# A change to a kernel

A Trainium2 kernel in raw Bass. Each change is traced through the code before it is run; then its result is given, and at the end why.

## The inputs

From the reference program:

~~~python
D_MODEL = 1024
BATCH = 1
SEQ = 256
DEPTH = 2
DEC_BATCH = 8
DEC_SEQ = 8
PAST_LEN = 256
PAGE_SIZE = 128
N_EVEN = (DEPTH + 1) // 2
N_ODD = DEPTH // 2
MOBA_HEADS = 8
MOBA_HEAD_DIM = 64
MOBA_BLOCK = 256
MOBA_TOPK = 3
QUERY_BLOCK = 128
ROPE_THETA = 10000.0
HG_HEADS = 4
HG_DK = 128
HG_DV = 128
HG_CHUNK = 64
LRU_WIDTH = D_MODEL
LRU_HEADS = 4
LRU_BLOCK = LRU_WIDTH // LRU_HEADS
CONV_WIDTH = 4
LRU_C = 8.0
N_GROUPS = 4
EXPERTS_PER_GROUP = 4
N_EXPERTS = N_GROUPS * EXPERTS_PER_GROUP
EXPERT_TOPK = 2
EXPERT_FF = D_MODEL // 2
NORM_EPS = 1e-6
MOBA_WIDTH = MOBA_HEADS * MOBA_HEAD_DIM
HG_KEY_WIDTH = HG_HEADS * HG_DK
HG_VAL_WIDTH = HG_HEADS * HG_DV
EVEN_SPLITS = (MOBA_WIDTH, 2 * MOBA_WIDTH, 3 * MOBA_WIDTH,
               3 * MOBA_WIDTH + HG_KEY_WIDTH,
               3 * MOBA_WIDTH + 2 * HG_KEY_WIDTH,
               3 * MOBA_WIDTH + 2 * HG_KEY_WIDTH + HG_VAL_WIDTH)
EVEN_IN_WIDTH = 3 * MOBA_WIDTH + 2 * HG_KEY_WIDTH + 2 * HG_VAL_WIDTH
~~~

The reference program's inputs, by name, type and shape:

~~~text
x_prompt: float32 [1, 256, 1024]
x_sample: float32 [8, 8, 1024]
c_prompt: float32 [1, 1024]
c_sample: float32 [8, 1024]
cache_k: float32 [1, 20, 128, 8, 64]
cache_v: float32 [1, 20, 128, 8, 64]
state_hgrn: float32 [1, 8, 4, 128, 128]
state_conv: float32 [1, 8, 3, 1024]
state_lru: float32 [1, 8, 1024]
page_table: int32 [8, 2]
ada_w: float32 [2, 1024, 6144]
ada_b: float32 [2, 6144]
norm_mix: float32 [2, 1024]
norm_ffn: float32 [2, 1024]
norm_final: float32 [1024]
w_in_even: float32 [1, 1024, 3584]
w_out_even: float32 [1, 1024, 1024]
hg_lower_bounds: float32 [2, 512]
hg_norm_w: float32 [1, 128]
w_in_odd: float32 [1, 1024, 2048]
conv_w: float32 [1, 4, 1024]
conv_b: float32 [1, 1024]
lru_wa: float32 [1, 4, 256, 256]
lru_ba: float32 [1, 1024]
lru_wx: float32 [1, 4, 256, 256]
lru_bx: float32 [1, 1024]
lru_lambda: float32 [1, 1024]
w_out_odd: float32 [1, 1024, 1024]
router_group_w: float32 [2, 1024, 4]
router_group_b: float32 [2, 4]
router_expert_w: float32 [2, 1024, 16]
router_expert_b: float32 [2, 16]
moe_w1: float32 [2, 16, 1024, 512]
moe_w3: float32 [2, 16, 1024, 512]
moe_w2: float32 [2, 16, 512, 1024]
~~~

## The kernel

This version passes the check below. Parts that the changes do not touch are left out, as marked.

~~~python
from contextlib import ExitStack
import numpy as np
import concourse.bass as bass
from concourse import mybir
P = 128
D = 1024
DT = D // P
NP_TOK, NS_SEQ, S_LEN = 256, 8, 8
NS_TOK = NS_SEQ * S_LEN
T = NP_TOK + NS_TOK
NSEQ = 1 + NS_SEQ
TT = 3
TROWS = (128, 128, 64)
HEADS, DH = 8, 64
PAIRS = HEADS // 2
HG = 4
CH = 8
NCHUNK = T // CH
PAGE = 128
PAST_PAGES = 2
GROUPS, EPG = 4, 4
NE = GROUPS * EPG
FF = 512
FT = FF // P
CONV = 4
N_PHYS = 20
EPS = 1e-6
SCALE = DH ** -0.5
FAR = -1e30
WIN = 72
SLOTS = 128
NOWHERE = 1000.0
PIECE = 4096
RING = 4
ADA_PIECES = 12
ADA_LAGS = 2
ADA_BESIDE = (1, 1, 1, 1, 1, 1, 0, 0, 0, 0)
ADA_HEADS = ADA_PIECES - ADA_LAGS - sum(ADA_BESIDE)
AT_ADA = 0
AT_EVEN = ADA_PIECES
AT_ADA1 = AT_EVEN + 4
AT_QKV = AT_ADA1 + ADA_PIECES - ADA_HEADS
AT_ADA_LATE = AT_QKV + 3
AT_EVEN_OUT = AT_ADA_LATE + ADA_HEADS
AT_MOE = (AT_EVEN_OUT + 2, AT_EVEN_OUT + 2 + 3 * NE + 7)
AT_ODD = AT_MOE[0] + 3 * NE
AT_LRU = AT_ODD + 4
AT_ODD_OUT = AT_LRU + 1
N_PIECES = AT_MOE[1] + 3 * NE
W1, W3, W2 = (0, 2, 5, 8), (1, 4, 7, 10), (3, 6, 9, 11)
assert AT_ODD_OUT + 2 == AT_MOE[1] and N_PIECES % RING == 0 and ADA_PIECES % RING == 0
C_ADAB = 0
C_NMIX = C_ADAB + 96
C_NFFN = C_NMIX + 16
C_NFIN = C_NFFN + 16
C_LB = C_NFIN + 8
C_HGW = C_LB + 8
C_CONVW = C_HGW + 1
C_CONVB = C_CONVW + 32
C_BA = C_CONVB + 8
C_BX = C_BA + 8
C_LAM = C_BX + 8
N_COLS = C_LAM + 8
K_ID = 0
K_COS = K_ID + P
K_SIN = K_COS + TT * DH
K_MP = K_SIN + TT * DH
K_MS = K_MP + 384
K_CM = K_MS + 256
K_RANK = K_CM + 4
K_EPS = K_RANK + 4
K_TRI = K_EPS + 1
K_IOTA = K_TRI + P
K_SGN = K_IOTA + P
K_OFF = K_SGN + NE
N_CONST = K_OFF + NE
ALU = mybir.AluOpType
ACT = mybir.ActivationFunctionType
F32 = mybir.dt.float32
BF16 = mybir.dt.bfloat16
AX = mybir.AxisListType.X
class Chain:
    def __init__(self, eng, sem):
        self.eng, self.sem, self.n, self.it, self.per = eng, sem, 0, None, 0
    def enter(self, it, per):
        self.it, self.per, self.start = it, per, self.n
    def leave(self, trips):
        assert self.n - self.start == self.per, (self.n - self.start, self.per)
        self.n, self.it = self.start + self.per * trips, None
    def __call__(self, ins):
        ins.then_inc(self.sem, 1)
        self.n += 1
        self.eng.wait_ge(self.sem, self.n if self.it is None else self.it * self.per + self.n)
def build(nc, I, O):
    ctx = ExitStack()
    with ctx:
        sems = {}
        def sem(name):
            if name not in sems:
                sems[name] = ctx.enter_context(nc.semaphore(name))
            return sems[name]
        def sb(name, *shape, dt=F32):
            return ctx.enter_context(nc.sbuf_tensor(name, list(shape), dt))
# ... lines 104 to 121 left out
        SCR = 24064
        scr = sb("scr", P, SCR)
        banks = ctx.enter_context(nc.psum_tensor("banks", [P, 8, 512], F32))
        ps = [banks[:, b, :] for b in range(8)]
        sadd = sb("sadd", P, 2, NS_TOK)
        def carve(at, *shape):
            n = int(np.prod(shape))
            assert at + n <= SCR, (at, n)
            v = scr[:, at:at + n]
            if len(shape) == 1:
                return v
            names = "abcd"[:len(shape)]
            return v.rearrange(f"p ({' '.join(names)}) -> p {' '.join(names)}",
                               **{c: s for c, s in zip(names, shape)})
        ident = const[:, K_ID:K_ID + P]
        B = HG * T
# ... lines 138 to 147 left out
        S_END = carve(12 * B, NSEQ, HG, P)
        S_ST = carve(12 * B + NSEQ * 512, 8, HG, P)
# ... lines 150 to 156 left out
        QX = carve(7168, PAIRS, NS_SEQ, 64)
        KV = [carve(at, 2, 2, 512) for at in (9216, 11264, 12 * B, 12 * B + 2048)]
# ... lines 159 to 161 left out
        assert 14912 <= 12 * B
        rt1 = carve(12 * B + NSEQ * 512, 512)
        rt2 = carve(12 * B + NSEQ * 512 + 512, 512)
        mixT = tmp
        mrow0 = carve(0, 1024)[0:NSEQ].rearrange("p (b n) -> p b n", b=2)
        mrow1 = tmp[0:NSEQ, 0:4, :].rearrange("p m t -> p (m t)")[:, 0:1024].rearrange("p (b n) -> p b n", b=2)
        mrow2 = carve(12 * B + NSEQ * 512 + 1024, 1024)[0:NSEQ].rearrange("p (b n) -> p b n", b=2)
        def mrow(j):
            return (mrow0 if j < ADA_PIECES else mrow1 if j < 2 * ADA_PIECES - ADA_HEADS else mrow2)[:, j % 2, :]
        def ada_bank(j):
            return (j % 2, 2) if j < ADA_PIECES else (4, 5) if j < 2 * ADA_PIECES - ADA_HEADS else (6, 7)
        gT = carve(0, DT, T)
        recP = carve(2560, DT, NP_TOK + 3)
        recS = carve(4632, DT, NS_SEQ, S_LEN + 3)
        hist = carve(21120, DT, NS_SEQ, 3)
        xc = carve(5336, DT, T)
        rT = carve(7896, DT, T)
        iT = carve(10456, DT, T)
        aT = carve(13016, DT, T)
        t1 = carve(15576, DT, T)
        hs = carve(18136, DT, T)
        lsp = carve(20696, 6, DT)
        lru0 = carve(20760, DT, NS_SEQ)
        ends = carve(20824, DT, NSEQ)
        cst = carve(20900, DT, NSEQ, 3)
        lg = carve(0, TT, 20)
        rt = carve(64, TT, 96)
        comb = carve(352, TT, NE + 4)
        slot = carve(412, TT, NE + 4)
        sel = carve(472, TT, NE)
        fits = carve(520, 16)
        yacc = carve(4840, DT, T)
        cdiag = carve(600, TT, P)
        cb = carve(1000, 2, T)
        sig = carve(1640, 2, T)
        act = carve(2280, 2, FT, T)
        pick = carve(600, TT * 4 * WIN // 2).bitcast(BF16)\
            .rearrange("p (t e n) -> p t e n", t=TT, e=4)
        spread = carve(1464, 2, TT, SLOTS)
        now = carve(2232, 2, TT, 4)
        back = carve(2256, T)
        sg = carve(2576, 2, FT, WIN)
        utok = carve(7400, TT, D)
        uparts = carve(15848, 3 * TT * D // 2).bitcast(BF16).rearrange("p (i t n) -> p i t n", i=3, t=TT)
        acts = carve(10472, 4, FT, SLOTS)
        xe = carve(12520, DT, 4, WIN)
        ye = carve(14824, 2, 512)
        def shift(s):
            l, w = s // 2, s % 2
            return mods[:, l, 24 * w:24 * w + 8, :]
        def gate(s):
            l, w = s // 2, s % 2
            return mods[:, l, 24 * w + 16:24 * w + 24, :]
        block = ctx.enter_context(nc.Block())
        @block.sync
        def _(sp):
            for s in range(RING):
                sp.dma_start(ring[s][:, :], I["w"][s, :, :]).then_inc(sem(f"piece_in{s}"), 16)
            with sp.Fori(1, N_PIECES // RING) as r:
                for s in range(RING):
                    sp.wait_ge(sem(f"piece_used{s}"), r)
                    sp.dma_start(ring[s][:, :], I["w"][r * RING + s, :, :]).then_inc(sem(f"piece_in{s}"), 16)
        @block.gpsimd
        def _(pool):
            pool.dma_start(pages[:, :], I["pages"]).then_inc(sem("pages_in"), 16)
            pool.memset(ones[:, :], 1.0).then_inc(sem("ones_ready"), 1)
            pool.wait_ge(sem("hgrn_done"), 1)
            pool.dma_start(O["hgrn"], S_END).then_inc(sem("hgrn_stored"), 16)
            pool.wait_ge(sem("pages_in"), 16)
            for b in range(NS_SEQ):
                if b == 2:
                    pool.wait_ge(sem("hgrn_stored"), 16)
                if b >= 4:
                    pool.wait_ge(sem("spv_used"), b - 3)
                for g in range(PAST_PAGES):
                    pg = pool.value_load(pages[0:1, 2 * b + g:2 * b + g + 1], min_val=0, max_val=N_PHYS - 1)
                    for i, src in enumerate((I["kT"], I["v"])):
                        pool.dma_start(KV[b % 4][:, i, g, :], src[bass.ds(pg, 1), :, :].rearrange("o p n -> p (o n)"))\
                            .then_inc(sem(f"past_in{b % 4}"), 16)
                if b == 3:
                    for n, (name, src) in enumerate((("k", ktk), ("v", vtok))):
                        pool.wait_ge(sem("qkv_ev"), 6 + 3 * n)
                        pool.dma_start(O[name][0:256, :].rearrange("(t p) n -> p t n", p=P), src[:, 0:2, :])\
                            .then_inc(sem("kv_stored"), 16)
                        pool.dma_start(O[name][256:T, :], src[0:64, 2, :]).then_inc(sem("kv_stored"), 16)
            def zero(l):
                pool.wait_ge(sem("u_ready"), 2 * l + 2)
                pool.memset(yacc, 0.0).then_inc(sem("zeroed"), 1)
                pool.memset(acts, 0.0).then_inc(sem("zeroed"), 1)
            psteps = Chain(pool, sem("pool_step"))
            def split(l):
                for t, r in enumerate(TROWS):
                    u = utok[0:r, t, :]
                    pool.wait_ge(sem("utok_ev"), 6 * l + 2 * t + 2)
                    psteps(pool.tensor_tensor(u, u, uparts[0:r, 0, t, :], ALU.subtract))
                    psteps(pool.tensor_copy(uparts[0:r, 1, t, :], u))
                    psteps(pool.tensor_tensor(u, u, uparts[0:r, 1, t, :], ALU.subtract))
                    pool.tensor_copy(uparts[0:r, 2, t, :], u).then_inc(sem("utok_split"), 1)
            pool.wait_ge(sem("kv_stored"), 64)
            zero(0)
            split(0)
            pool.wait_ge(sem("h_ready"), 2)
            pool.dma_start(hist, I["convT"]).then_inc(sem("hist_in"), 16)
            pool.dma_start(lru0, I["lruT"]).then_inc(sem("hist_in"), 16)
            pool.wait_ge(sem("ends_ready"), 1)
            pool.dma_start(O["lruT"], ends).then_inc(sem("ends_stored"), 16)
            pool.dma_start(O["convT"], cst).then_inc(sem("ends_stored"), 16)
            zero(1)
            split(1)
            pool.wait_ge(sem("hgrn_stored"), 16)
            pool.wait_ge(sem("ends_stored"), 32)
        @block.scalar
        def _(e):
            def loads(*which):
                for name, dst in which:
                    e.dma_start(dst, I[name]).then_inc(sem(f"{name}_in"), 16)
            loads(("cT", cT[:, :, :]), ("const", const[:, :]), ("cols", cols[:, :]), ("xT", hT[:, :, :]))
            def norm(n):
                if n == 0:
                    e.wait_ge(sem("xT_in"), 16)
                    e.wait_ge(sem("const_in"), 16)
                else:
                    e.wait_ge(sem("h_ready"), n)
                for c in range(2):
                    e.activation(tmp[:, 4 * c:4 * c + 4, :], hT[:, 4 * c:4 * c + 4, :], ACT.Square)\
                        .then_inc(sem("sq_ready"), 1)
                e.wait_ge(sem("sumsq_ready"), n + 1)
                e.activation(stat[:, 0:2], ps[7][:, 0:2], ACT.Sqrt, bias=const[:, K_EPS:K_EPS + 1], scale=1.0 / D)\
                    .then_inc(sem("rms_ready"), 1)
                e.activation(stat[0:64, 2:3], ps[7][0:64, 2:3], ACT.Sqrt, bias=const[0:64, K_EPS:K_EPS + 1],
                             scale=1.0 / D).then_inc(sem("rms_ready"), 1)
            def router(l):
                for n, (dst, src) in enumerate(((rt[:, :, 4:8], rt[:, :, 0:4]), (rt[:, :, 41:42], rt[:, :, 40:41]))):
                    e.wait_ge(sem("rexp_in"), 2 * l + n + 1)
                    e.activation(dst, src, ACT.Exp).then_inc(sem("rexp_out"), 1)
            def dense(l):
                def expert(n, it=None):
                    for f in range(FT):
                        k = n * FT + f
                        base = 0 if it is None else it * (4 * FT)
                        e.wait_ge(sem(f"h1_ps{l}"), base + k + 1)
                        if it is not None or k >= 2:
                            e.wait_ge(sem(f"h13_used{l}"), base + k - 1)
                        e.activation(sig[:, f % 2, :], ps[2 * (f % 2)][:, 0:T], ACT.Sigmoid)\
                            .then_inc(sem(f"sg_ready{l}"), 1)
# ... lines 307 to 311 left out
            def routed(l):
                def four(it=None):
                    def k(x, per):
                        return x if it is None else it * per + x
                    for d in range(DT):
                        e.wait_ge(sem(f"xe_ps{l}"), k(d + 1, DT))
                        e.copy(xe[:, d, :, :], ps[5 + d % 2][:, 0:4 * WIN].rearrange("p (e n) -> p e n", e=4))\
                            .then_inc(sem(f"xe_ev{l}"), 1)
                    for n in range(4):
                        e.wait_ge(sem(f"h1_ps{l}"), k(n + 1, 4))
                        if it is not None or n >= 2:
                            e.wait_ge(sem(f"act_in{l}"), k(n - 1, 4))
                        e.activation(sg[:, n % 2, :, :], ps[2 + n % 2][:, 0:FT * WIN].rearrange("p (f n) -> p f n", f=FT),
                                     ACT.Sigmoid).then_inc(sem(f"sg_ready{l}"), 1)
                        if n >= 2:
                            e.wait_ge(sem(f"ye_ps{l}"), k(n - 1, 2))
                            e.copy(ye[:, 1, :], ps[6][:, :]).then_inc(sem(f"ye_eva{l}"), 1)
# ... lines 329 to 331 left out
            def experts(l):
                for n in range(6):
                    t, d0 = n // 2, 512 * (n % 2)
                    e.wait_ge(sem("utok_ps"), 6 * l + n + 1)
                    e.copy(uparts[0:TROWS[t], 0, t, d0:d0 + 512], ps[n % 4][0:TROWS[t], :])
                    e.copy(utok[0:TROWS[t], t, d0:d0 + 512], ps[n % 4][0:TROWS[t], :]).then_inc(sem("utok_ev"), 1)
                router(l)
                e.wait_ge(sem("over_ready"), l + 1)
                over = e.value_load(over_i[0:1, 0:1], min_val=0, max_val=T)
                with e.If(over > 0):
                    dense(l)
                with e.Else():
                    routed(l)
            def ada_row(j, trips=None):
                k = 0 if trips is None else trips * RING
                e.wait_ge(sem("ada_ps"), k + j + 1)
                if trips is not None or j >= 2:
                    e.wait_ge(sem("ada_turned"), k + j - 1)
                e.copy(mrow(j), ps[ada_bank(j)[0]][0:NSEQ, :]).then_inc(sem("ada_row"), 1)
# ... lines 351 to 372 left out
            for h in range(HEADS):
                if 1 <= h <= ADA_HEADS:
                    ada_row(2 * ADA_PIECES - ADA_HEADS + h - 1)
                e.wait_ge(sem("pmax_ready"), h + 1)
                for q, (lo, hi) in enumerate(((0, 128), (128, 384))):
                    e.activation(sc[:, h % 2, lo:hi], sc[:, h % 2, lo:hi], ACT.Exp, bias=sm[:, h % 2, q:q + 1],
                                 accum_out=sm[:, h % 2, 4 + q:5 + q]).then_inc(sem("pexp_ready"), 1)
# ... lines 380 to 408 left out
        def _(pe):
            mm = pe.matmul
            def piece(n, rounds=None):
                v = 16 * (n // RING + 1)
                pe.wait_ge(sem(f"piece_in{n % RING}"), v if rounds is None else rounds * 16 + v)
            gone = []
            def used(n):
                gone.append(n % RING)
            def group(out, pairs, first=True, final=True):
                for i, (a, b) in enumerate(pairs):
                    last = mm(out, a, b, start=(first and i == 0), stop=(final and i == len(pairs) - 1))
                    if gone and i < len(pairs) - 1:
                        last.then_inc(sem(f"piece_used{gone.pop(0)}"), 1)
                return last
            def norm(n):
                for c in range(2):
                    pe.wait_ge(sem("sq_ready"), 2 * n + c + 1)
                for t, rows in enumerate(TROWS):
                    last = group(ps[7][0:rows, t:t + 1],
                                 [(tmp[:, k, P * t:P * t + rows], ones[:, 0:1]) for k in range(DT)])
                last.then_inc(sem("sumsq_ready"), 1)
                pe.wait_ge(sem("rdiag_ready"), n + 1)
                for t, rows in enumerate(TROWS):
                    last = mm(ps[6][:, P * t:P * t + rows], ones[0:rows, :], diag[0:rows, t, 0:rows],
                              start=True, stop=True)
                last.then_inc(sem("rstd_ready"), 1)
            def project(at, src, name, n0=0, src_tiles=DT):
                piece(at)
                for m in range(4):
                    n = n0 + m
                    if n >= 4:
                        pe.wait_ge(sem(f"{name}_ev"), n - 3)
                    last = group(ps[n % 4][:, 0:T],
                                 [(w8[at % RING][:, k, P * m:P * m + P], src[:, k, :]) for k in range(DT)])
                    last.then_inc(sem(f"{name}_ps"), 1)
                used(at)
            pe.wait_ge(sem("cT_in"), 16)
            def ada_product(j, at, trips=None):
                k = 0 if trips is None else trips * RING
                bank = ps[ada_bank(j)[0]]
                piece(at, trips)
                if j >= ADA_PIECES:
                    pe.wait_ge(sem("ada_row"), j)
                elif trips is not None or j >= 2:
                    pe.wait_ge(sem("ada_row"), k + j - 1)
                group(bank[0:NSEQ, :], [(cT[:, kk, :], w8[at % RING][:, kk, :]) for kk in range(DT)])\
                    .then_inc(sem("ada_ps"), 1)
                used(at)
            def ada_turn(j, trips=None):
                k = 0 if trips is None else trips * RING
                pe.wait_ge(sem("ada_row"), k + j + 1)
                if trips is not None or j >= 1:
                    pe.wait_ge(sem("ada_ev"), k + j)
                bank = ps[ada_bank(j)[1]]
                for m in range(4):
                    last = mm(bank[:, NSEQ * m:NSEQ * m + NSEQ], mrow(j)[:, P * m:P * m + P],
                              ident[0:NSEQ, 0:NSEQ], start=True, stop=True)
                last.then_inc(sem("ada_turned"), 1)
# ... lines 467 to 484 left out
            for d in range(CH):
                if d == 1:
                    pe.wait_ge(sem("ada_row"), ADA_PIECES + 1)
                X = (xlag, xlag2)[d % 2]
# ... lines 489 to 496 left out
            def turn(t, which=(0, 1)):
                rows = TROWS[t]
                if t == 0:
                    pe.wait_ge(sem("ktil_ready"), 1)
                for n in which:
                    src = (suf, prj[:, 8:12, :])[n]
                    if 2 * t + n >= 1:
                        pe.wait_ge(sem("turn_ev"), 2 * t + n)
                    for h in range(HG):
                        last = pe.transpose(ps[7][0:rows, P * h:P * h + P], src[:, h, P * t:P * t + rows], ident)
                    last.then_inc(sem("turn_ps"), 1)
# ... lines 508 to 522 left out
            def outputs(G):
                if G < 8:
                    pe.wait_ge(sem("chain"), 2 * G + 2)
                if G >= 1:
                    pe.wait_ge(sem("inter_ev"), G)
                for c in range(4):
                    j = 4 * G + c
                    for h in range(HG):
                        S = S_ST[:, j % 8, h, :] if G < 8 else S_END[:, j - 31, h, :]
                        last = mm(ps[6][:, 32 * h + 8 * c:32 * h + 8 * c + 8], S, prj[:, h, 8 * j:8 * j + 8],
                                  start=True, stop=True)
                last.then_inc(sem("inter_ps"), 1)
# ... lines 535 to 559 left out
            pe.wait_ge(sem("osq_ready"), 1)
            for t, rows in enumerate(TROWS):
                for h in range(HG):
                    last = mm(ps[7][0:rows, 4 * t + h:4 * t + h + 1], tlag[:, h, P * t:P * t + rows], ones[:, 0:1],
# ... lines 564 to 566 left out
            for h in range(HG):
                for t, rows in enumerate(TROWS):
                    last = mm(ps[h][:, P * t:P * t + rows], ones[0:rows, :], odiag[0:rows, t, h, 0:rows],
                              start=True, stop=True)
# ... lines 571 to 573 left out
            for i in range(3):
                piece(AT_QKV + i)
                for t, rows in enumerate(TROWS):
                    if n >= 6:
                        pe.wait_ge(sem("qkv_ev"), n - 5)
# ... lines 579 to 583 left out
            for src in (qtok, ktk):
                for t, rows in enumerate(TROWS):
                    pe.wait_ge(sem("qkv_ev"), max(n - 5, 6))
                    for p in range(PAIRS):
# ... lines 588 to 593 left out
            def prompt_scores(h):
                p, e = h // 2, 64 * (h % 2)
                if h >= 2:
                    pe.wait_ge(sem("pmask_done"), h - 1)
                o = ps[h % 2]
                mm(o[:, 0:128], qT[e:e + 64, p, 0:128], kTn[e:e + 64, p, 0:128], start=True, stop=True)
                mm(o[:, 128:384], qT[e:e + 64, p, 128:256], kTn[e:e + 64, p, 0:256], start=True, stop=True)\
                    .then_inc(sem("pscore_ps"), 1)
# ... lines 602 to 664 left out
            def project_out(at, src, name):
                for i in range(2):
                    project(at + i, src, name, 4 * i)
            pe.wait_ge(sem("spv_ev"), 4)
            project_out(AT_EVEN_OUT, mixT, "res0")
            def router(l):
                pe.wait_ge(sem("u_ready"), 2 * l + 2)
                if l == 0:
                    pe.wait_ge(sem("rw_in"), 16)
                    pe.wait_ge(sem("rb_in"), 16)
                for t, rows in enumerate(TROWS):
                    last = group(ps[5][0:rows, 20 * t:20 * t + 20],
                                 [(uT[:, k, P * t:P * t + rows], rw[:, l, k, :]) for k in range(DT)]
                                 + [(ones[0:1, 0:rows], rb[0:1, l, :])])
                last.then_inc(sem("logits_ps"), 1)
            def dense(l):
                def expert(n, it=None):
                    at1, at3, at2 = (AT_MOE[l] + w[n] for w in (W1, W3, W2))
                    r3 = None if it is None else it * 3
                    def k(v, per):
                        return v if it is None else it * (4 * per) + v
                    pe.wait_ge(sem(f"cdiag_ready{l}"), k(n + 1, 1))
                    for t, rows in enumerate(TROWS):
                        last = mm(ps[7][:, P * t:P * t + rows], ones[0:rows, :], cdiag[0:rows, t, 0:rows],
                                  start=True, stop=True)
# ... lines 690 to 692 left out
                    for f in range(FT):
                        g = FT * n + f
                        if it is not None or g >= 2:
                            pe.wait_ge(sem(f"h13_used{l}"), k(g - 1, FT))
                        for i, at in enumerate((at1, at3)):
                            w = w8[at % RING]
                            last = group(ps[2 * (f % 2) + i][:, 0:T],
# ... lines 700 to 705 left out
                    for m in range(DT):
                        g = DT * n + m
                        if it is not None or g >= 3:
                            pe.wait_ge(sem(f"out_ev{l}"), k(g - 2, DT))
                        last = group(ps[4 + m % 3][:, 0:T],
                                     [(w4[at2 % RING][:, f, P * m:P * m + P], act[:, n % 2, f, :]) for f in range(FT)])
                        last.then_inc(sem(f"out_ps{l}"), 1)
                    used(at2)
                for n in range(4):
                    expert(n)
                with pe.Fori(1, 4) as it:
                    for n in range(4):
                        expert(n, it)
                group(ps[7][:, 0:1], [(ones[:, :], ones[:, 0:1])] * 2)
            def slots(l):
                for n in range(6):
                    t, d0 = n // 2, 4 * (n % 2)
                    rows = TROWS[t]
                    if n >= 4:
                        pe.wait_ge(sem("utok_ev"), 6 * l + n - 3)
                    for d in range(4):
                        last = pe.transpose(ps[n % 4][0:rows, P * d:P * d + P], uT[:, d0 + d, P * t:P * t + rows], ident)
                    last.then_inc(sem("utok_ps"), 1)
                pe.wait_ge(sem("sel_ready"), l + 1)
                tri = const[:, K_TRI:K_TRI + P]
                for t, rows in enumerate(TROWS):
                    group(ps[6][0:rows, NE * t:NE * t + NE],
                          [(ones[:, 0:rows], sel[:, i, :]) for i in range(t)] + [(tri[0:rows, 0:rows], sel[0:rows, t, :])])
                group(ps[6][:, 64:64 + NE], [(ones[0:r, :], sel[0:r, t, :]) for t, r in enumerate(TROWS)])\
                    .then_inc(sem("pos_ps"), 1)
            def routed(l):
                def four(it=None):
                    def k(x, per):
                        return x if it is None else it * per + x
                    later = it is not None
                    r3 = it * 3 if later else None
                    at1, at3, at2 = ([AT_MOE[l] + x for x in w] for w in (W1, W3, W2))
                    pe.wait_ge(sem(f"pick_ready{l}"), k(1, 1))
                    if not later:
                        pe.wait_ge(sem("utok_split"), TT * (l + 1))
                    for d in range(DT):
                        if later or d >= 2:
                            pe.wait_ge(sem(f"xe_ev{l}"), k(d - 1, DT))
                        last = group(ps[5 + d % 2][:, 0:4 * WIN].rearrange("p (e n) -> p e n", e=4),
                                     [(uparts[0:r, i, t, P * d:P * d + P], pick[0:r, t, :, :])
                                      for t, r in enumerate(TROWS) for i in range(3)])
                        last.then_inc(sem(f"xe_ps{l}"), 1)
                    pe.wait_ge(sem(f"xe_ev{l}"), k(DT, DT))
                    def hidden(e, at, bank, name):
                        piece(at, r3)
                        if name == "h1" and (later or e >= 2):
                            pe.wait_ge(sem(f"act_in{l}"), k(e - 1, 4))
                        if name == "h3" and (later or e >= 1):
                            pe.wait_ge(sem(f"act_in{l}"), k(e, 4))
                        for f in range(FT):
                            last = group(ps[bank][:, WIN * f:WIN * f + WIN],
                                         [(w8[at % RING][:, kk, P * f:P * f + P], xe[:, kk, e, :]) for kk in range(DT)])
                        last.then_inc(sem(f"{name}_ps{l}"), 1)
                        used(at)
                    def outputs_of(e):
                        at, pair = at2[e], e // 2
                        piece(at, r3)
                        if e % 2 == 0 and (later or pair >= 1):
                            pe.wait_ge(sem(f"ye_evv{l}"), k(pair, 2))
                            pe.wait_ge(sem(f"ye_eva{l}"), k(pair, 2))
                        pe.wait_ge(sem(f"act_in{l}"), k(e + 1, 4))
                        for half in range(2):
                            last = group(ps[5 + half], [(acts[:, e, f, :], w4[at % RING][:, f, 512 * half:512 * half + 512])
                                                        for f in range(FT)], first=(e % 2 == 0), final=(e % 2 == 1))
                        if e % 2:
                            last.then_inc(sem(f"ye_ps{l}"), 1)
                        used(at)
                    def scatter(pair):
                        pe.wait_ge(sem(f"spread_ready{l}"), k(pair + 1, 2))
                        if later or pair >= 1:
                            pe.wait_ge(sem(f"out_ev{l}"), k(8 * pair - 2, 16))
                        for t, r in enumerate(TROWS):
                            last = group(ps[1][:, P * t:P * t + r], [(spread[0:r, i, t, :], ident[0:r, 0:r]) for i in range(2)])
                        last.then_inc(sem(f"back_ps{l}"), 1)
                        pe.wait_ge(sem(f"ye_evv{l}"), k(pair + 1, 2))
                        pe.wait_ge(sem(f"ye_eva{l}"), k(pair + 1, 2))
                        pe.wait_ge(sem(f"back_ev{l}"), k(pair + 1, 2))
                        for d in range(DT):
                            if d >= 3:
                                pe.wait_ge(sem(f"out_ev{l}"), k(8 * pair + d - 2, 16))
                            elif d < 2 and (later or pair >= 1):
                                pe.wait_ge(sem(f"out_ev{l}"), k(8 * pair + d - 1, 16))
                            mm(ps[(7, 0, 1)[d % 3]][:, 0:T], ye[:, d // 4, P * (d % 4):P * (d % 4) + P], back,
# ... lines 794 to 811 left out
            def experts(l):
                slots(l)
                pe.wait_ge(sem("over_ready"), l + 1)
                over = pe.value_load(over_i[0:1, 0:1], min_val=0, max_val=T)
                before = list(gone)
                with pe.If(over > 0):
                    dense(l)
                after = list(gone)
                gone[:] = before
                with pe.Else():
                    routed(l)
                assert gone == after
            norm(1)
            router(0)
# ... lines 826 to 845 left out
            norm(4)
            assert not gone
        @block.vector
        def _(v):
            step = Chain(v, sem("v_step"))
            tt, ts, stt, cp = v.tensor_tensor, v.tensor_scalar, v.scalar_tensor_tensor, v.tensor_copy
            MUL, ADD, SUB, MAX, MIN, EQ, GE = ALU.mult, ALU.add, ALU.subtract, ALU.max, ALU.min, ALU.is_equal, ALU.is_ge
            def over(ap, n, axis=2):
                s = list(ap.shape)
                return ap.unsqueeze(axis).broadcast_to(s[:axis] + [n] + s[axis:])
            def bt(x):
                return x.rearrange("p (b t) -> p b t", t=S_LEN)
            def bt3(x):
                return x.rearrange("p m (b t) -> p m b t", t=S_LEN)
            def norm_roots(n):
                v.wait_ge(sem("rms_ready"), 2 * n + 2)
                step(v.reciprocal(stat[:, 4:6], stat[:, 0:2]))
                step(v.reciprocal(stat[0:64, 6:7], stat[0:64, 2:3]))
                for t, rows in enumerate(TROWS):
                    last = ts(diag[0:rows, t, :], ident[0:rows, :], stat[0:rows, 4 + t:5 + t], None, MUL)
                last.then_inc(sem("rdiag_ready"), 1)
                v.wait_ge(sem("rstd_ready"), n + 1)
                step(tt(tmp[:, :, :], hT[:, :, :], over(ps[6][:, 0:T], DT, 1), MUL))
            def norm(n):
                if n:
# ... lines 871 to 876 left out
                for m in range(DT):
                    ts(uT[:, m, 0:NP_TOK], tmp[:, m, 0:NP_TOK], gain[:, n, m, 0:1], shift(n)[:, m, 0:1], MUL, ADD)
                step(tt(bt3(uT[:, :, NP_TOK:T]), bt3(tmp[:, :, NP_TOK:T]), over(gain[:, n, :, 1:NSEQ], S_LEN, 3), MUL))
                tt(bt3(uT[:, :, NP_TOK:T]), bt3(uT[:, :, NP_TOK:T]), over(shift(n)[:, :, 1:NSEQ], S_LEN, 3), ADD)\
                    .then_inc(sem("u_ready"), 1)
            def residual(n, name):
                for m in range(DT):
                    v.wait_ge(sem(f"{name}_ps"), m + 1)
                    src = ps[m % 4]
                    step(tt(bt(sadd[:, m % 2, :]), bt(src[:, NP_TOK:T]), over(gate(n)[:, m, 1:NSEQ], S_LEN), MUL))
                    stt(hT[:, m, 0:NP_TOK], src[:, 0:NP_TOK], gate(n)[:, m, 0:1], hT[:, m, 0:NP_TOK], MUL, ADD)\
                        .then_inc(sem(f"{name}_ev"), 1)
                    last = tt(hT[:, m, NP_TOK:T], hT[:, m, NP_TOK:T], sadd[:, m % 2, :], ADD)
                last.then_inc(sem("h_ready"), 1)
            def top1(src, m, eq, c, oh):
                step(v.tensor_reduce(rt[:, :, m:m + 1], src, AX, MAX))
                step(tt(rt[:, :, eq:eq + 4], src, rt[:, :, m:m + 1].broadcast_to([P, TT, 4]), GE))
                step(tt(rt[:, :, eq:eq + 4], rt[:, :, eq:eq + 4], over(const[:, K_RANK:K_RANK + 4], TT, 1), MUL))
                step(v.tensor_reduce(rt[:, :, c:c + 1], rt[:, :, eq:eq + 4], AX, MAX))
                step(tt(rt[:, :, oh:oh + 4], rt[:, :, eq:eq + 4], rt[:, :, c:c + 1].broadcast_to([P, TT, 4]), EQ))
            def router(l):
                if l == 0:
# ... lines 899 to 904 left out
                top1(lg[:, :, 0:4], 8, 12, 16, 20)
                tt(rt[:, :, 0:4], lg[:, :, 0:4], rt[:, :, 8:9].broadcast_to([P, TT, 4]), SUB).then_inc(sem("rexp_in"), 1)
                for g in range(GROUPS):
                    last = tt(rt[:, :, 24 + 4 * g:28 + 4 * g], lg[:, :, 4 + 4 * g:8 + 4 * g],
                              rt[:, :, 20 + g:21 + g].broadcast_to([P, TT, 4]), MUL)
                step(last)
                step(tt(rt[:, :, 24:32], rt[:, :, 24:32], rt[:, :, 32:40], ADD))
# ... lines 912 to 921 left out
                step(tt(rt[:, :, 69:70], rt[:, :, 68:69], rt[:, :, 41:42], MUL))
                tt(rt[:, :, 52:56], rt[:, :, 52:56], rt[:, :, 68:69].broadcast_to([P, TT, 4]), MUL)
                step(tt(rt[:, :, 64:68], rt[:, :, 64:68], rt[:, :, 69:70].broadcast_to([P, TT, 4]), MUL))
                step(tt(rt[:, :, 72:76], rt[:, :, 52:56], rt[:, :, 64:68], ADD))
                for g in range(GROUPS):
                    last = tt(comb[:, :, 4 * g:4 * g + 4], rt[:, :, 72:76],
                              rt[:, :, 20 + g:21 + g].broadcast_to([P, TT, 4]), MUL)
                step(last)
            def slots(l):
                sgn, off = const[:, K_SGN:K_SGN + NE], const[:, K_OFF:K_OFF + NE]
                slots_ = slot[:, :, 0:NE]
                step(ts(sel, comb[:, :, 0:NE], 0.0, None, ALU.is_gt))
                v.memset(slot, 0.0).then_inc(sem("sel_ready"), 1)
                v.wait_ge(sem("sel_ready"), l + 1)
                v.wait_ge(sem("pos_ps"), l + 1)
                cp(slot[:, 0:2, 0:NE], ps[6][:, 0:2 * NE].rearrange("p (t n) -> p t n", t=2))
                step(cp(slot[0:64, 2, 0:NE], ps[6][0:64, 2 * NE:3 * NE]))
                v.tensor_reduce(fits[0:1, 0:1], ps[6][0:1, 64:64 + NE], AX, MAX)
                v.tensor_reduce(fits[0:1, 4:12], ps[6][0:1, 64:64 + NE].rearrange("p (a b) -> p a b", b=2), AX, ADD)
                step(tt(slots_, slots_, over(sgn, TT, 1), MUL))
                step(v.tensor_reduce(fits[0:1, 1:2], fits[0:1, 4:12], AX, MAX))
                ts(fits[0:1, 0:1], fits[0:1, 0:1], -float(WIN), None, ADD)
                ts(fits[0:1, 1:2], fits[0:1, 1:2], -float(SLOTS), None, ADD)
                step(tt(slots_, slots_, over(off, TT, 1), ADD))
                step(ts(fits[0:1, 2:3], fits[0:1, 0:1], fits[0:1, 1:2], None, MAX))
                step(tt(slots_, slots_, sel, MUL))
                ts(over_i[0:1, 0:1], fits[0:1, 2:3], 0.0, None, MAX).then_inc(sem("over_ready"), 1)
                step(ts(slots_, slots_, -NOWHERE, None, ADD))
            def routed(l):
                link = Chain(v, sem(f"expert_step{l}"))
                iota = const[:, K_IOTA:K_IOTA + SLOTS]
                def picks(after=None):
                    at = slice(0, 4) if after is None else bass.ds(after * 4 + 4, 4)
                    cp(now[:, 0, :, :], slot[:, :, at])
                    link(cp(now[:, 1, :, :], comb[:, :, at]))
                    for e in range(4):
                        w = iota[:, 0:WIN] if e % 2 == 0 else iota[:, SLOTS - WIN:SLOTS]
                        last = tt(pick[:, :, e, :], over(w, TT, 1), now[:, 0, :, e:e + 1].broadcast_to([P, TT, WIN]), EQ)
                    last.then_inc(sem(f"pick_ready{l}"), 1)
                def four(it=None):
                    def k(x, per):
                        return x if it is None else it * per + x
                    later = it is not None
                    def spread_pair(pair):
                        if later or pair >= 1:
                            v.wait_ge(sem(f"back_ps{l}"), k(pair, 2))
                        for i in range(2):
                            for t, r in enumerate(TROWS):
                                e = 2 * pair + i
                                last = ts(spread[0:r, i, t, :], iota[0:r, :], now[0:r, 0, t, e:e + 1],
                                          now[0:r, 1, t, e:e + 1], EQ, MUL)
                        last.then_inc(sem(f"spread_ready{l}"), 1)
                    def gated(e):
                        lo = 0 if e % 2 == 0 else SLOTS - WIN
                        a, s = acts[:, e, :, lo:lo + WIN], sg[:, e % 2, :, :]
                        h1, h3 = (ps[b][:, 0:FT * WIN].rearrange("p (f n) -> p f n", f=FT) for b in (2 + e % 2, 4))
                        v.wait_ge(sem(f"sg_ready{l}"), k(e + 1, 4))
                        link(tt(s, s, h1, MUL))
                        v.wait_ge(sem(f"h3_ps{l}"), k(e + 1, 4))
                        tt(a, s, h3, MUL).then_inc(sem(f"act_in{l}"), 1)
                    def half_out(pair):
                        v.wait_ge(sem(f"ye_ps{l}"), k(pair + 1, 2))
                        cp(ye[:, 0, :], ps[5][:, :]).then_inc(sem(f"ye_evv{l}"), 1)
                    def gather_out(pair):
                        v.wait_ge(sem(f"back_ps{l}"), k(pair + 1, 2))
                        cp(back, ps[1][:, 0:T]).then_inc(sem(f"back_ev{l}"), 1)
                    def add_out(pair):
                        for d in range(DT):
                            v.wait_ge(sem(f"out_ps{l}"), k(8 * pair + d + 1, 16))
                            tt(yacc[:, d, :], yacc[:, d, :], ps[(7, 0, 1)[d % 3]][:, 0:T], ADD).then_inc(sem(f"out_ev{l}"), 1)
                    spread_pair(0)
                    gated(0)
                    gated(1)
                    half_out(0)
                    gated(2)
                    gather_out(0)
                    add_out(0)
                    spread_pair(1)
                    gated(3)
                    picks(0 if it is None else it)
                    half_out(1)
                    gather_out(1)
                    add_out(1)
                    v.wait_ge(sem(f"out_ev{l}"), k(16, 16))
# ... lines 1006 to 1011 left out
            def experts(l):
# ... lines 1013 to 1021 left out
                for m in range(DT):
                    stt(hT[:, m, 0:NP_TOK], yacc[:, m, 0:NP_TOK], gate(n)[:, m, 0:1], hT[:, m, 0:NP_TOK], MUL, ADD)
                step(tt(bt3(yacc[:, :, NP_TOK:T]), bt3(yacc[:, :, NP_TOK:T]), over(gate(n)[:, :, 1:NSEQ], S_LEN, 3), MUL))
                tt(hT[:, :, NP_TOK:T], hT[:, :, NP_TOK:T], yacc[:, :, NP_TOK:T], ADD).then_inc(sem("h_ready"), 1)
            def dense(l):
                step = Chain(v, sem(f"expert_step{l}"))
                def expert(n, it=None):
                    def k(x, per):
                        return x if it is None else it * (4 * per) + x
                    if it is not None or n >= 1:
                        v.wait_ge(sem(f"cb_ps{l}"), k(n, 1))
                    for t, rows in enumerate(TROWS):
                        c = comb[0:rows, t, n:n + 1] if it is None else comb[0:rows, t, bass.ds(it * 4 + n, 1)]
                        last = ts(cdiag[0:rows, t, :], ident[0:rows, :], c, None, MUL)
                    last.then_inc(sem(f"cdiag_ready{l}"), 1)
# ... lines 1037 to 1061 left out
            def ada(j, trips=None):
                at = 4 * j if trips is None else trips * (4 * RING) + 4 * j
                v.wait_ge(sem("ada_turned"), j + 1 if trips is None else trips * RING + (j + 1))
                tt(flat_mods[:, bass.ds(at, 4), :],
                   ps[ada_bank(j)[1]][:, 0:4 * NSEQ].rearrange("p (m b) -> p m b", b=NSEQ),
                   over(cols[:, bass.ds(at + C_ADAB, 4)], NSEQ), ADD).then_inc(sem("ada_ev"), 1)
            def gains(l):
                v.wait_ge(sem("ada_ev"), ADA_PIECES * (l + 1))
                for w in range(2):
                    c = (C_NMIX, C_NFFN)[w] + 8 * l
                    last = stt(gain[:, 2 * l + w, :, :], mods[:, l, 24 * w + 8:24 * w + 16, :], 1.0,
                               over(cols[:, c:c + 8], NSEQ), ADD, MUL)
                step(last)
            for j in range(RING):
# ... lines 1076 to 1096 left out
            def c8(x):
                return x.rearrange("p h (c t) -> p (h c) t", t=CH)
            def lag_out(d):
                v.wait_ge(sem("lag_ps"), d + 1)
                s = banks[:, 4 * (d % 2):4 * (d % 2) + 4, 0:NCHUNK * (CH - d)].rearrange("p h (c t) -> p h c t", t=CH - d)
                vals = v_.rearrange("p h (c t) -> p h c t", t=CH)[:, :, :, 0:CH - d]
                dst = (oB if d == 0 else tlag).rearrange("p h (c t) -> p h c t", t=CH)[:, :, :, d:CH]
                last = tt(dst, s, vals, MUL)
                last.then_inc(sem("lag_ev"), 1)
                v.wait_ge(sem("lag_ev"), d + 1)
                if d:
                    step(tt(c8(oB)[:, :, d:CH], c8(oB)[:, :, d:CH], c8(tlag)[:, :, d:CH], ADD))
# ... lines 1109 to 1134 left out
            def turn(t):
                rows = TROWS[t]
                v.wait_ge(sem("turn_ps"), 2 * t + 1)
                cp(ktok[0:rows, t % 2, :], ps[7][0:rows, :]).then_inc(sem("turn_ev"), 1)
                v.wait_ge(sem("turn_ps"), 2 * t + 2)
                for c in range(4):
                    last = ts(vexp[0:rows, t % 2, c, :], ps[7][0:rows, :], const[0:rows, K_CM + c:K_CM + c + 1], None, MUL)
                last.then_inc(sem("turn_ev"), 1)
            def chain(G):
                for half in range(2):
                    u = 2 * G + half
                    v.wait_ge(sem("upd_ps"), u + 1)
                    for c in (2 * half, 2 * half + 1):
# ... lines 1148 to 1155 left out
                        for h in range(HG):
                            S = S_ST[:, j % 8, h, :] if G < 8 else S_END[:, j - 31, h, :]
                            So = (S_END[:, 0, h, :] if j == 31 else S_ST[:, (j + 1) % 8, h, :]) if G < 8 else S
                            U = ps[2 * (u % 2) + h // 2][:, 256 * (h % 2) + P * (c % 2):256 * (h % 2) + P * (c % 2) + P]
# ... lines 1160 to 1164 left out
            def inter(G):
                v.wait_ge(sem("inter_ps"), G + 1)
                tt(oB[:, :, 32 * G:32 * G + 32], oB[:, :, 32 * G:32 * G + 32],
                   ps[6][:, 0:128].rearrange("p (h n) -> p h n", h=HG), ADD).then_inc(sem("inter_ev"), 1)
# ... lines 1169 to 1185 left out
            step(v.reciprocal(stat[0:64, 40:44], stat[0:64, 24:28]))
            for t, rows in enumerate(TROWS):
                for h in range(HG):
                    c = 32 + 4 * t + h
# ... lines 1190 to 1196 left out
            for n in range(9):
                t, rows = n % 3, TROWS[n % 3]
                v.wait_ge(sem("qkv_ps"), n + 1)
                src = ps[n % 6][0:rows, :]
# ... lines 1201 to 1207 left out
                sin = const[0:rows, K_SIN + DH * t:K_SIN + DH * t + DH]
                tt(a, x, over(cos, HEADS, 1), MUL)
                tt(b[:, :, 0:32], x[:, :, 32:64], over(sin[:, 0:32], HEADS, 1), MUL)
                step(tt(b[:, :, 32:64], x[:, :, 0:32], over(sin[:, 32:64], HEADS, 1), MUL))
                dst = (qtok, ktk)[n // 3][0:rows, t, :]
                tt(dst, rt1[0:rows, :], rt2[0:rows, :], ADD).then_inc(sem("qkv_ev"), 1)
                v.wait_ge(sem("qkv_ev"), n + 1)
            for n in range(9, 15):
                w, t = (n - 9) // 3, n % 3
                rows = TROWS[t]
                v.wait_ge(sem("qkv_ps"), n + 1)
                cp(qkT[:, w, :, P * t:P * t + rows], ps[n % 6][:, :].rearrange("p (a n) -> p a n", a=4)[:, :, 0:rows])\
# ... lines 1220 to 1226 left out
            def prompt_front(h):
                s = sm[:, h % 2, :]
                v.wait_ge(sem("pscore_ps"), h + 1)
                x = sc[:, h % 2, :]
                stt(x, ps[h % 2][:, 0:384], SCALE, const[:, K_MP:K_MP + 384], MUL, ADD).then_inc(sem("pmask_done"), 1)
                v.wait_ge(sem("pmask_done"), h + 1)
                v.tensor_reduce(s[:, 2:3], x[:, 0:128], AX, MAX)
                step(v.tensor_reduce(s[:, 3:4], x[:, 128:384], AX, MAX))
                ts(s[:, 0:2], s[:, 2:4], -1.0, None, MUL).then_inc(sem("pmax_ready"), 1)
# ... lines 1236 to 1287 left out
            L = [lsp[:, i, :] for i in range(6)]
# ... lines 1289 to 1337 left out
            v.wait_ge(sem("lru_ev"), 16)
            tt(rT, rT, over(L[5], T), MUL).then_inc(sem("loga_ready"), 1)
            step(tt(iT, iT, xc, MUL))
            v.wait_ge(sem("a_ready"), 2)
# ... lines 1342 to 1361 left out
_OUTS = {"yT": (P, DT, T), "k": (T, 512), "v": (T, 512), "hgrn": (P, NSEQ, HG, P),
         "convT": (P, DT, NSEQ, 3), "lruT": (P, DT, NSEQ)}
def shape_constants():
    f = np.float32
    K = np.zeros((P, N_CONST), f)
# ... lines 1367 to 1369 left out
    pos = np.concatenate([np.arange(NP_TOK), np.tile(PAST_PAGES * PAGE + np.arange(S_LEN), NS_SEQ)]).astype(f)
# ... lines 1371 to 1394 left out
def kernel(**a):
# ... lines 1396 to 1398 left out
    def feat(x):
        return np.ascontiguousarray(x.reshape(x.shape[0], -1, P).transpose(2, 1, 0))
    def columns(x):
        return x.reshape(-1, P).T
    def pieces(w, n):
        k = w.shape[0] // P
        return w.reshape(k, P, -1, n).transpose(2, 1, 0, 3).reshape(-1, P, k * n)
# ... lines 1406 to 1433 left out
    I = {k[3:]: nc.dram_tensor(k, x.shape, mybir.dt.from_np(x.dtype), kind="ExternalInput").ap() for k, x in arrays.items()}
    O = {k: nc.dram_tensor(f"out_{k}", s, F32, kind="ExternalOutput").ap() for k, s in _OUTS.items()}
# ... lines 1436 to 1442 left out
    C = np.ascontiguousarray
# ... lines 1444 to 1448 left out
~~~

## The check

Each version is built for the chip and then run in the instruction-level simulator with its race detector on. The run must end, and the outputs must be finite and agree with the reference within bounds. A version can fail by a data race, a semaphore race, a deadlock, NaN or inf, wrong values, a read of memory that it has not written, or a refusal by the build. The simulator fills memory that was never written with NaN and refuses most reads of bytes that still belong to an earlier tile.

## Change 1, to the kernel above

~~~diff
--- before.py
+++ after.py
@@ -195,8 +195,10 @@
         cb = carve(1000, 2, T)
         sig = carve(1640, 2, T)
         act = carve(2280, 2, FT, T)
-        pick = carve(600, TT * 4 * WIN // 2).bitcast(BF16)\
+        pick0 = carve(600, TT, 4, WIN)
+        pick = carve(22400, TT * 4 * WIN // 2).bitcast(BF16)\
             .rearrange("p (t e n) -> p t e n", t=TT, e=4)
+        rest = carve(21312, D)
         spread = carve(1464, 2, TT, SLOTS)
         now = carve(2232, 2, TT, 4)
         back = carve(2256, T)
@@ -251,9 +253,11 @@
             psteps = Chain(pool, sem("pool_step"))
             def split(l):
                 for t, r in enumerate(TROWS):
-                    u = utok[0:r, t, :]
+                    u = rest[0:r, :]
+                    if TT * l + t:
+                        pool.wait_ge(sem("utok_split"), TT * l + t)
                     pool.wait_ge(sem("utok_ev"), 6 * l + 2 * t + 2)
-                    psteps(pool.tensor_tensor(u, u, uparts[0:r, 0, t, :], ALU.subtract))
+                    psteps(pool.tensor_tensor(u, utok[0:r, t, :], uparts[0:r, 0, t, :], ALU.subtract))
                     psteps(pool.tensor_copy(uparts[0:r, 1, t, :], u))
                     psteps(pool.tensor_tensor(u, u, uparts[0:r, 1, t, :], ALU.subtract))
                     pool.tensor_copy(uparts[0:r, 2, t, :], u).then_inc(sem("utok_split"), 1)
@@ -741,14 +745,17 @@
                     r3 = it * 3 if later else None
                     at1, at3, at2 = ([AT_MOE[l] + x for x in w] for w in (W1, W3, W2))
                     pe.wait_ge(sem(f"pick_ready{l}"), k(1, 1))
-                    if not later:
+                    if later:
                         pe.wait_ge(sem("utok_split"), TT * (l + 1))
+                    else:
+                        pe.wait_ge(sem("utok_ev"), 6 * l + 6)
                     for d in range(DT):
                         if later or d >= 2:
                             pe.wait_ge(sem(f"xe_ev{l}"), k(d - 1, DT))
                         last = group(ps[5 + d % 2][:, 0:4 * WIN].rearrange("p (e n) -> p e n", e=4),
                                      [(uparts[0:r, i, t, P * d:P * d + P], pick[0:r, t, :, :])
-                                      for t, r in enumerate(TROWS) for i in range(3)])
+                                      for t, r in enumerate(TROWS) for i in range(3)] if later else
+                                     [(utok[0:r, t, P * d:P * d + P], pick0[0:r, t, :, :]) for t, r in enumerate(TROWS)])
                         last.then_inc(sem(f"xe_ps{l}"), 1)
                     pe.wait_ge(sem(f"xe_ev{l}"), k(DT, DT))
                     def hidden(e, at, bank, name):
@@ -956,7 +963,7 @@
                     link(cp(now[:, 1, :, :], comb[:, :, at]))
                     for e in range(4):
                         w = iota[:, 0:WIN] if e % 2 == 0 else iota[:, SLOTS - WIN:SLOTS]
-                        last = tt(pick[:, :, e, :], over(w, TT, 1), now[:, 0, :, e:e + 1].broadcast_to([P, TT, WIN]), EQ)
+                        last = tt((pick0 if after is None else pick)[:, :, e, :], over(w, TT, 1), now[:, 0, :, e:e + 1].broadcast_to([P, TT, WIN]), EQ)
                     last.then_inc(sem(f"pick_ready{l}"), 1)
                 def four(it=None):
                     def k(x, per):
~~~

### Trace

1. The diff, in order.
- Carves: `pick0 = carve(600, TT, 4, WIN)` is new and F32. `pick` (BF16) moves from 600 to 22400. `rest = carve(21312, D)` is new.
- Pool `split`: `u` becomes `rest[0:r, :]`. It gains a wait on `utok_split` at `TT * l + t` when nonzero, and the first subtract reads `utok` and writes `rest`.
- PE `four`: the first trip waits `utok_ev` at `6 * l + 6`, and later trips wait `utok_split` at `TT * (l + 1)`. The first trip multiplies `utok` by `pick0` (3 pairs), later trips `uparts` by `pick` (9 pairs), into banks 5 and 6.
- Vector `picks`: it writes `pick0` when `after is None`, else `pick`.

2. Bounds. `pick0` has 3*4*72 = 864 words, 600..1464, and `spread` starts at 1464. `fits` ends at 536. `pick` has 432 words, 22400..22832, below SCR 24064. `rest` is 21312..22336. `scr` does not grow. `hist` is 8*8*3 = 192 words, 21120..21312, so it stops where `rest` begins. `cst` ends at 21116 and `uparts` is 15848..20456. In the routed phase `now` is 2232..2256, `back` ends at 2576, `sg` at 3152, `yacc` is 4840..7400, `utok` 7400..10472, `acts` ends at 12520, `xe` at 14824 and `ye` at 15848. Nothing overlaps. `cdiag` and `cb` share words with `pick0`, but belong to the dense branch, and only one branch runs per layer.

3. Does `rest` or `pick` hit live data of an earlier phase? B = 1280, so `S_ST` is 19968..24064 and `mrow2` is 20992..22016. Both overlap `rest`, and `S_ST` also overlaps `pick`. Pool reaches `split(0)` after `zero(0)`, which waits `u_ready` at 2, raised by Vector's second norm. That norm waits `rstd_ready` 2, raised by a PE matmul later than the late ada turns that read `mrow2` and the `outputs` that read `S_ST`. PE matmuls complete in program order, as the Trainium skill's TensorE page states. ACT's writes to `mrow2` reach PE through `ada_row`. The exact places of the late ada calls are partly left out, but `AT_ADA_LATE` precedes `AT_EVEN_OUT` in the piece order. `KV` ends at 19456 and `rt2` at 20992, below `rest`. The S_END store covers 15360..19968 and misses both. Closed on the printed carves.

4. Layer 1 contents: `hs` ends at 20696, `lsp` at 20744, `lru0` at 20824, `ends` at 20896. None reaches 21312. The hist DMA ends exactly at the boundary. No clash.

5. Pool `split` by hand. l=0, t=0: there is no self wait; it waits `utok_ev` 2, writes `rest[0:128]` = utok − part 0, and the Chain waits; part 1 is copied; subtract, Chain wait; part 2 is copied and increments `utok_split` to 1. t=1: the wait for 1 guards the overwrite of `rest` against that unchained copy, which reads `rest`. Pool instructions are not a barrier between Q7 cores by the skill's GPSIMD page, and here a semaphore wait exists anyway. t=2 waits 2, r=64. l=1, t=0 waits 3*1+0 = 3, reached at the end of `split(0)`. l=1, t=2 waits 5. Each value is produced by an earlier Pool instruction, so no cycle and no ambiguous increment arises. Rows 0:r of `rest` are written before they are read.

6. First PE trip. Who writes `utok` before the read? ACT's six copies each increment `utok_ev`; 6*0+6 = 6 and 6*1+6 = 12 match. The `utok` copy carries the increment, so all three row tiles have landed. The `uparts` copy before it has no increment of its own, but this trip does not read `uparts`. Pool no longer writes `utok`, so PE and Pool only read it together. Had `u` stayed in `utok`, this would race; `u = rest[0:r, :]` closes that.

7. Later PE trips read `uparts`, needing Pool's parts 1 and 2 and ACT's part 0. `utok_split` 3 (or 6) comes after Pool's `utok_ev` waits, so both writers are covered. The value is trip-independent, right for a semaphore that only rises. ACT's next-layer writes to `utok` follow PE's loop, which waited for `utok_split`, and each utok subtract is chained before its increment. The dense branch still relies on left-out lines for Pool's order, but Pool touched `utok` and `uparts` there before as well.

8. Does the first trip lose an order that came through the removed wait? `zero(l)` precedes `split(l)`, so `utok_split` also implied that `yacc` and `acts` were cleared. Vector writes `acts` in `gated` and adds into `yacc` in `add_out`. The memsets increment `zeroed` twice per layer; its consumer is not printed and lies in partly left out `experts` or `routed`. The dense branch also accumulates into `yacc` without any `utok_split` wait printed, which suggests a separate `zeroed` wait, but this one cannot be proved.

9. Does `pick0` exist before the read? The initial `picks()` call lies in left-out lines of `routed`. With `after=None` it selects `pick0` and increments `pick_ready`, and PE waits for 1. `picks(0)` in the first trip writes `pick` and raises `pick_ready` to 2; trip 1 waits k(1,1) = 2 and reads `pick`. Trip 2 waits 3, written by `picks(1)`. In trip 3, `picks(3)` reads columns 16..20 of `comb` and `slot`, width NE+4 = 20, in bounds, and writes a `pick` no one reads.

10. Is `pick` overwritten while PE reads it? In trip 1, `picks(1)` follows `gated(3)`, which waits `h3_ps` k(4,4) = 8, after the trip's xe products on PE. Closed. Layer 1's writes come after layer 0's reads through Vector's waits on `out_ps`.

11. Operands. Both sides of the first-trip matmul are F32: lhsT `utok[0:r, t, 128 cols]`, rhs `[r, 4, 72]`. K is r on both, starting at partition 0. Output is 288 F32 = 1152 bytes, inside one bank. A one-hot F32 product picks the same value that three BF16 parts rebuild, so values hold. `t=2` uses 64 rows on both sides.

12. Piece release: `group` now has 3 pairs, so up to two pops per group. The `norm` groups of 8 pairs run beforehand and drain `gone`; eight xe groups follow anyway. `assert gone == after` is not disturbed by this.

13. Weighing: no printed line yields a fault. The riskiest new access is PE reading `utok` during Pool's split, closed by `u = rest[0:r, :]` and the `utok_ev` wait. What remains is the unseen `zeroed` wait and the unseen attention carves. The forecast is a pass.

Verdict before the run: it passes the check (chance of passing: 87 in 100).

### Result

The version passed the check.

## Why change 1 passed

A near version failed with a data race:

~~~text
RaceCondition: Single-core race (core 0)
WRITE(scr) without proper synchronization with prior op READ(scr) which is Pool instruction #50, but this WRITE is only synchronized with Pool instructions through #49.
Prior Instruction I-364 :  PL TensorCopy wait:S[pool_step]>=3 out=[dt.bfloat16@scr_set+37840:[[48128, 128], [1, 1024]]] in=[dt.float32@scr_set+21312:[[24064, 128], [1, 1024]]]  update:S[utok_split]++1
Current Instruction I-366 :  PL TensorTensor wait:S[utok_ev]>=4 out=[dt.float32@scr_set+21312:[[24064, 128], [1, 1024]]] in=[dt.float32@scr_set+8424:[[24064, 128], [1, 1024]], dt.bfloat16@scr_set+32720:[[48128, 128], [1, 1024]]] op=AluOpType.subtract  update:S[pool_step]++1
~~~

From that version to this one:

~~~diff
--- before.py
+++ after.py
@@ -255,4 +255,6 @@
                 for t, r in enumerate(TROWS):
                     u = rest[0:r, :]
+                    if TT * l + t:
+                        pool.wait_ge(sem("utok_split"), TT * l + t)
                     pool.wait_ge(sem("utok_ev"), 6 * l + 2 * t + 2)
                     psteps(pool.tensor_tensor(u, utok[0:r, t, :], uparts[0:r, 0, t, :], ALU.subtract))
~~~

The change moves the Pool residual from `utok[0:r, t, :]`, a separate area for each `t`, to the single buffer `u = rest[0:r, :]`. This lets the first PE trip read an unmodified `utok`, but creates reuse inside `split`. The last copy of each row tile reads `u` and is not wrapped in `psteps`; it only increments `utok_split`. The next tile's first subtract overwrites the same words.

The near version lacks the self wait, and its message names this pair. I-364 is the `t = 0` copy: it reads `scr` at 21312 and writes part 2 at BF16 offset 2*15848 + 6*1024 = 37840. I-366 is the `t = 1` subtract: it writes 21312, reads `utok` at 7400 + 1024 = 8424, and waits only on `utok_ev` 4. The checker counts Pool synchronized through #49, while the read is #50.

`pool.wait_ge(sem("utok_split"), TT * l + t)` waits for 1 there, then 2, 3, 4 and 5, exactly the number of earlier final copies. The rule comes from the message: Pool issue order alone does not order the pair.

The GPSIMD page warns about partitions that a different core served. Here all operands start at partition 0, so each core meets its own rows. Harm on a chip from the near version is not shown, and not run.

The trace in hindsight. The forecast was right. Step 5 decided it: it named the "unchained copy, which reads `rest`" as the access guarded by the wait for 1, the very pair in the near version's message. 

Step 13 ranked PE's read of `utok` as the riskiest access, while the near run shows the reuse of `rest` to be the one that broke.

Steps 3, 8 and 9 rested partly on left-out lines: the placing of the late ada calls, the consumer of `zeroed`, and the initial `picks()` call. The pass settles these for the simulator's run only, and says nothing about the chip. Step 7's remark on the dense branch also leans on left-out lines; whether the run took that branch is not shown.

To carry over. When a change replaces per-iteration areas with one shared scratch buffer on Pool, check that the last read of each iteration is waited for before the next iteration's first write, including a read whose increment goes to another semaphore than the chain's.
